# A change to a kernel

A Trainium2 kernel in Tile for eight cores. Each change is traced through the code before it is run; then its result is given, and at the end why.

## The inputs

From the reference program:

~~~python
D_MODEL = 1024
BATCH = 1
SEQ = 2048
DEPTH = 1
GDN_HEADS = 8
GDN_HEAD_DIM = 128
GDN_WIDTH = GDN_HEADS * GDN_HEAD_DIM
GDN_CONV = 4
CHUNK = 64
CONV_WIDTH = 1024
SHORT_CONV = 3
MIX_WIDTH = GDN_WIDTH + CONV_WIDTH
EPS = 1e-6
PROJ_SPLITS = (
    3 * GDN_WIDTH,
    GDN_WIDTH,
    GDN_HEADS,
    GDN_HEADS,
    CONV_WIDTH,
    CONV_WIDTH,
    CONV_WIDTH,
    CONV_WIDTH,
)
PROJ_WIDTH = sum(PROJ_SPLITS)
kernel_name = "hybrid_gdn_shortconv_block"
_drawn_inputs = setup_float32
def setup_float32(seed: int = 0) -> dict:
    key = jax.random.key(0)
    ks = jax.random.split(key, 12)
    f32 = jnp.float32
    x = jax.random.normal(ks[0], (BATCH, SEQ, D_MODEL), f32)
    norm_in_w = 1.0 + 0.02 * jax.random.normal(ks[1], (DEPTH, D_MODEL), f32)
    w_in = jax.random.normal(ks[2], (DEPTH, D_MODEL, PROJ_WIDTH), f32) * D_MODEL ** -0.5
    conv_qkv_w = jax.random.normal(ks[3], (DEPTH, GDN_CONV, 3 * GDN_WIDTH), f32) * GDN_CONV ** -0.5
    A_log = jnp.log(jax.random.uniform(ks[4], (DEPTH, GDN_HEADS), f32, minval=1.0, maxval=16.0))
    dt = jnp.exp(jax.random.uniform(ks[5], (DEPTH, GDN_HEADS), f32,
                                    minval=math.log(1e-3), maxval=math.log(1e-1)))
    dt_bias = dt + jnp.log(-jnp.expm1(-dt))
    gdn_norm_w = 1.0 + 0.02 * jax.random.normal(ks[6], (DEPTH, GDN_HEAD_DIM), f32)
    conv_w = jax.random.normal(ks[7], (DEPTH, SHORT_CONV, CONV_WIDTH), f32) * SHORT_CONV ** -0.5
    conv_b = 0.01 * jax.random.normal(ks[8], (DEPTH, CONV_WIDTH), f32)
    w_out = jax.random.normal(ks[9], (DEPTH, MIX_WIDTH, D_MODEL), f32) * MIX_WIDTH ** -0.5
    final_norm_w = 1.0 + 0.02 * jax.random.normal(ks[10], (D_MODEL,), f32)
    return {"x": x, "norm_in_w": norm_in_w, "w_in": w_in, "conv_qkv_w": conv_qkv_w,
            "A_log": A_log, "dt_bias": dt_bias, "gdn_norm_w": gdn_norm_w,
            "conv_w": conv_w, "conv_b": conv_b, "w_out": w_out,
            "final_norm_w": final_norm_w}
def setup_float32(seed=0):
    import zlib
    import numpy as np
    out = dict(_drawn_inputs(seed))
    spreads = {}
    factors = {'norm_in_w': 2.811, 'gdn_norm_w': 7.763, 'conv_b': 8.0, 'final_norm_w': 2.923}
    for name, (base, spread) in spreads.items():
        noise = np.random.default_rng([zlib.crc32(name.encode()), seed]).standard_normal(out[name].shape)
        drawn = base * np.exp(spread * noise) if base else spread * noise
        out[name] = jnp.asarray(drawn.astype(out[name].dtype))
    for name, factor in factors.items():
        out[name] = (out[name] * factor).astype(out[name].dtype)
    return out
def setup_inputs():
    return {k: jnp.asarray(v).astype(jnp.bfloat16) for k, v in setup_float32(0).items()}
~~~

## The kernel

This version passes the check below.

~~~python
from concourse import mybir
import concourse.bass as bass
from concourse.kernels.custom_comms.operand import DstId, remote_transfer
from concourse.libnrt import PhysicalAddress, get_dma_mask_from_physical, logical_to_physical_core_id
BF = mybir.dt.bfloat16
F32 = mybir.dt.float32
I32 = mybir.dt.int32
AF = mybir.ActivationFunctionType
OP = mybir.AluOpType
GROUPS = [list(range(8))]
EPS = 1e-6
def input_shard_spec():
    return {}
def bc(ap, axis, n):
    u = ap.unsqueeze(axis)
    shp = list(u.shape)
    shp[axis] = n
    return u.to_broadcast(shp)
def kernel(tc, ins, outs):
    nc = tc.nc
    out = outs[0]
    x = ins["x"][0]
    w_in = ins["w_in"][0].rearrange("(k p) c -> p k c", p=128)
    w_out = ins["w_out"][0].rearrange("(k p) c -> p k c", p=128)
    cq = ins["conv_qkv_w"][0]
    cw = ins["conv_w"][0]
    pid = nc.sync.partition_id()
    from contextlib import ExitStack
    with ExitStack() as es:
        cst = es.enter_context(tc.sbuf_pool(name="cst", bufs=1))
        big = es.enter_context(tc.sbuf_pool(name="big", bufs=4))
        wk = es.enter_context(tc.sbuf_pool(name="wk", bufs=2))
        ps = es.enter_context(tc.psum_pool(name="ps", bufs=2))
        def mm(o, l, r, start=True, stop=True, **kw):
            return nc.tensor.matmul(o, lhsT=l, rhs=r, start=start, stop=stop, **kw)
        warm = cst.tile([128, 1], F32, name="warm")
        nc.vector.memset(warm[:], 0.0)
        nc.scalar.activation(out=warm[:], in_=warm[:], func=AF.Sqrt)
        xt = [wk.tile([128, 1024], BF, tag="yt", name="xt0", bufs=1), wk.tile([128, 1024], BF, tag="oz", name="xt1", bufs=1)]
        def loadx(h):
            nc.sync.dma_start(out=xt[h][:], in_=x.rearrange("(s q) d -> s q d", s=4)[2 * h:2 * h + 2, bass.ds(pid * 64, 64), :])
        loadx(0)
        loadx(1)
        COLS = [0, 1024, 2048, 3072, 6160, 5136, 4112, 7184]
        W = [cst.tile([128, 8, 128], BF, name=f"w{i}") for i in range(8)]
        def loadw(i):
            return nc.sync.dma_start(out=W[i][:], in_=w_in[:, :, bass.ds(pid * 128 + COLS[i], 128)])
        loadw(1)
        loadw(0)
        prm = cst.tile([32, 128], BF, name="prm")
        nc.vector.memset(prm[:], 0.0)
        prn = cst.tile([32, 128], BF, name="prn")
        nc.vector.memset(prn[:], 0.0)
        nc.scalar.dma_start(out=prn[0:8, :], in_=ins["norm_in_w"][0].rearrange("(k p) -> k p", p=128))
        nc.scalar.dma_start(out=prn[8:9, :], in_=ins["gdn_norm_w"][:, :])
        nc.sync.dma_start(out=prm[8:20, :], in_=cq[:, :].rearrange("j (b c) -> j b c", b=3)[:, :, bass.ds(pid * 128, 128)])
        nc.sync.dma_start(out=prm[20:23, :], in_=cw[:, bass.ds(pid * 128, 128)])
        nc.sync.dma_start(out=prm[23:24, :], in_=ins["conv_b"][:, bass.ds(pid * 128, 128)])
        wab = cst.tile([128, 8, 16], BF, name="wab")
        nc.scalar.dma_start(out=wab[:], in_=w_in[:, :, 4096:4112])
        dtb = cst.tile([128, 8], BF, name="dtb")
        nc.scalar.dma_start(out=dtb[:], in_=ins["dt_bias"][:, :].to_broadcast([128, 8]))
        alg = cst.tile([128, 8], BF, name="alg")
        nc.scalar.dma_start(out=alg[:], in_=ins["A_log"][:, :].to_broadcast([128, 8]))
        def order(inst, dep, sync=True):
            tc.add_manual_dep(inst.ins, dep.ins.name, mybir.DependencyInfo(mybir.DependencyClass.Sync if sync else mybir.DependencyClass.NoSync, mybir.DependencyReason.DATA), reason="order")
        ET = mybir.EngineType
        man = ExitStack()
        man.enter_context(tc.manual_schedule(engines={ET.PE, ET.DVE, ET.Activation}))
        ji = cst.tile([128, 128], I32, name="ji")
        ii = cst.tile([128, 128], I32, name="ii")
        nc.gpsimd.iota(ji[:], [[0, 128]], base=0, channel_multiplier=1)
        nc.gpsimd.iota(ii[:], [[1, 128]], base=0, channel_multiplier=0)
        xi = cst.tile([128, 128], I32, name="xi")
        nc.vector.tensor_tensor(out=xi[:], in0=ji[:], in1=ii[:], op=OP.bitwise_xor)
        pairi = cst.tile([128, 128], I32, name="pairi")
        identf = cst.tile([128, 128], F32, name="identf")
        nc.vector.tensor_tensor(out=identf[:], in0=ji[:], in1=ii[:], op=OP.is_equal)
        ident = cst.tile([128, 128], BF, name="ident")
        nc.vector.tensor_copy(out=ident[:], in_=identf[:])
        uincl = cst.tile([128, 128], F32, name="uincl")
        nc.vector.tensor_tensor(out=uincl[:], in0=ji[:], in1=ii[:], op=OP.is_le)
        lstr = cst.tile([128, 128], F32, name="lstr")
        nc.vector.tensor_tensor(out=lstr[:], in0=ji[:], in1=ii[:], op=OP.is_gt)
        negm = cst.tile([128, 128], BF, name="negm")
        nc.vector.tensor_scalar(out=negm[:], in0=lstr[:], scalar1=-1e30, scalar2=None, op0=OP.mult)
        ustr = cst.tile([128, 128], F32, name="ustr")
        nc.vector.tensor_tensor(out=ustr[:], in0=ji[:], in1=ii[:], op=OP.is_lt)
        xu = cst.tile([128, 128], F32, name="xu")
        nc.vector.tensor_tensor(out=xu[:], in0=xi[:], in1=ustr[:], op=OP.mult)
        onef = cst.tile([128, 128], F32, name="onef")
        nc.vector.memset(onef[:], 1.0)
        oneb = cst.tile([128, 1], BF, name="oneb")
        nc.vector.memset(oneb[:], 1.0)
        nh = cst.tile([128, 8], F32, name="nh")
        nc.vector.memset(nh[:], -0.5)
        epst = cst.tile([128, 1], F32, name="epst")
        nc.vector.memset(epst[:], EPS)
        pair = cst.tile([128, 128], F32, name="pair")
        nc.vector.tensor_single_scalar(out=pairi[:], in_=xi[:], scalar=63, op=OP.bitwise_and)
        pair_inst = nc.vector.tensor_scalar(out=pair[:], in0=pairi[:], scalar1=0.0, scalar2=None, op0=OP.is_equal)
        oh = cst.tile([128, 16], BF, name="oh")
        ohi = cst.tile([128, 16], I32, name="ohi")
        nc.vector.tensor_single_scalar(out=ohi[:], in_=xi[:, 0:16], scalar=15, op=OP.bitwise_and)
        nc.vector.tensor_scalar(out=oh[:], in0=ohi[:], scalar1=0.0, scalar2=None, op0=OP.is_equal)
        gv3 = cst.tile([128, 112], F32, name="gv3")
        nc.vector.memset(gv3[:], 0.0)
        def spin(n):
            sp = ps.tile([128, 4, 128], F32, tag="lev", bufs=1, name="spin")
            for _ in range(n):
                mm(sp[:], ident[:], bc(ident[:], 1, 4))
        pn = ps.tile([128, 32], BF, tag="g", name="pn")
        nc.tensor.transpose(pn[:], prn[:], ident[0:32, 0:32])
        nw = cst.tile([128, 16], F32, name="nw")
        gnw = cst.tile([128, 1], F32, name="gnw")
        spin(7)
        ss = cst.tile([128, 2], F32, name="ss")
        rstd = cst.tile([128, 2], F32, name="rstd")
        mine = [cst.tile([128, 2, 8, 64], BF, name=f"mine{h}") for h in range(2)]
        ev = [big.tile([128, 8, 8, 64], BF, tag="big", name=f"ev{s}") for s in range(4)]
        junk = cst.tile([128, 1024], BF, name="junk")
        pg = ps.tile([128, 2, 16], F32, tag="o", bufs=1, name="pg")
        def gather(s, dep=None, ks=slice(0, 8)):
            if dep is not None:
                m = mine[s // 2][0:1, s % 2, 0, 0:1]
                order(nc.gpsimd.tensor_copy(out=m, in_=m), dep)
            dst = ev[s][:, :, ks, :]
            with tc.collective(replica_groups=GROUPS, shared_outs=[dst], sems=1, stream=f"ag{s}{ks.start}") as cc:
                (recv,) = cc.sems
                inc = cc.remote_dma_broadcast_einops(dst.rearrange("p r k t -> p r (k t)"), mine[s // 2][:, s % 2, ks].rearrange("p k t -> p (k t)"), remote_sem=recv, repeat="R p f -> S p R f")
                cc.wait_inc(recv, inc, acquire=[dst])
        pt = [None, None]
        def square(h):
            nc.scalar.activation(out=junk[:], in_=xt[h][:], func=AF.Square, accum_out=ss[:, h:h + 1])
        def rms(h):
            nc.scalar.activation(out=rstd[:, h:h + 1], in_=ss[:, h:h + 1], func=AF.Sqrt, scale=1.0 / 1024, bias=epst[:])
        def rinv(h):
            return nc.vector.reciprocal(out=rstd[:, h:h + 1], in_=rstd[:, h:h + 1])
        xs = [wk.tile([128, 1024], BF, tag="yo", name="xs0", bufs=1), junk]
        def scale(h):
            nc.vector.tensor_scalar(out=xs[h][:], in0=xt[h][:], scalar1=rstd[:, h:h + 1], scalar2=None, op0=OP.mult)
            pt[h] = ps.tile([128, 8, 128], BF, tag="g", name=f"pt{h}")
            for kb in range(8):
                nc.tensor.transpose(pt[h][:, kb, :], xs[h][:, kb * 128:(kb + 1) * 128], ident[:])
        def norm(h, s, ks=slice(0, 8)):
            nc.vector.tensor_tensor(out=mine[h][:, s, ks], in0=pt[h][:, ks, s * 64:s * 64 + 64], in1=bc(nw[:, ks], 2, 64), op=OP.mult)
        square(0)
        rms(0)
        square(1)
        rms(1)
        negA = cst.tile([128, 8], F32, name="negA")
        nc.scalar.activation(out=negA[:], in_=alg[:], func=AF.Exp)
        nc.scalar.activation(out=warm[:], in_=warm[:], func=AF.Softplus)
        rinv(0)
        scale(0)
        nc.vector.tensor_copy(out=nw[:], in_=pn[:, 0:16])
        rsi = rinv(1)
        scale(1)
        for ks in (slice(0, 4), slice(4, 8)):
            norm(0, 0, ks)
            gather(0, None, ks)
        norm(0, 1)
        norm(1, 0)
        norm(1, 1)
        for h in range(2):
            for kb in range(8):
                for s in range(2):
                    mm(pg[s * 64:s * 64 + 64, h, :], mine[h][:, s, kb, :], wab[:, kb, :], start=(kb == 0), stop=(kb == 7))
        E = []
        for l in range(1, 7):
            t = cst.tile([128, 4, 128], BF, name=f"E{l}")
            order(nc.gpsimd.tensor_copy(out=t[:], in_=bc(ident[:], 1, 4)), rsi, False)
            E.append(t)
        UmB = [[cst.tile([128, 4, 128], BF, name=f"Um{l}_{e}") for l in range(1, 7)] for e in range(2)]
        pre = cst.tile([128, 2, 8], F32, name="pre")
        gsend = cst.tile([128, 8, 2, 2], F32, name="gsend")
        gall = cst.tile([128, 8, 2, 2], F32, name="gall")
        nc.vector.tensor_tensor(out=pre[:], in0=pg[:, :, 8:16], in1=bc(dtb[:], 1, 2), op=OP.add)
        nc.scalar.activation(out=pre[:], in_=pre[:], func=AF.Softplus)
        nc.vector.tensor_copy(out=gsend[:, :, :, 0].rearrange("p s h -> p h s"), in_=pg[:, :, 0:8])
        gi = nc.vector.scalar_tensor_tensor(out=gsend[:, :, :, 1].rearrange("p s h -> p h s"), in0=pre[:], scalar=-1.0, in1=bc(negA[:], 1, 2), op0=OP.mult, op1=OP.mult)
        with tc.collective(replica_groups=GROUPS, shared_outs=[gall[:]], sems=1, stream="gate") as cc:
            (recv,) = cc.sems
            inc = cc.remote_dma_broadcast_einops(gall[:].rearrange("p r h k -> p r (h k)"), gsend[:].rearrange("p r h k -> p r (h k)"), remote_sem=recv, rearrange="R P S F -> S P R F")
            cc.wait_inc(recv, inc, acquire=[gall[:]])
        gather(1, gi)
        order(loadw(2), gi)
        loadw(3)
        for i in range(4, 8):
            loadw(i)
        def late_loads(dep):
            fnw2 = cst.tile([128, 512], BF, name="fnw2")
            xr = [cst.tile([128, 512], BF, name=f"xr{q}") for q in range(4)]
            wo = cst.tile([128, 16, 1024], BF, name="wo")
            for i in (2, 3, 0, 1):
                order(nc.sync.dma_start(out=wo[:, 4 * i:4 * i + 4, :], in_=w_out[:, 4 * i:4 * i + 4, :]), dep)
            for hf in range(2):
                pr, sl = slice(hf * 64, hf * 64 + 64), slice(hf * 512, hf * 512 + 512)
                order(nc.sync.dma_start(out=fnw2[pr, :], in_=ins["final_norm_w"][sl].unsqueeze(0).to_broadcast([64, 512])), dep)
                for q in range(4):
                    order(nc.sync.dma_start(out=xr[q][pr, :], in_=x[bass.ds(pid * 64 + q * 512, 64), sl]), dep)
            return fnw2, xr, wo
        gl = []
        for l in range(8):
            t = cst.tile([128, 128], BF, name=f"gge{l}")
            nc.vector.tensor_scalar(out=t[:], in0=xu[:], scalar1=float(2 ** l), scalar2=None, op0=OP.is_ge)
            gl.append(t)
        msk = []
        for l in range(7):
            t = cst.tile([128, 128], BF, name=f"msk{l}")
            nc.vector.tensor_tensor(out=t[:], in0=gl[l][:], in1=gl[l + 1][:], op=OP.subtract)
            msk.append(t)
        for e in range(2):
            for l in range(6):
                order(nc.gpsimd.memset(UmB[e][l][:], 0.0), gi, False)
        beta = cst.tile([128, 16], F32, name="beta")
        gv = gv3[:, 0:16]
        DT = cst.tile([128, 16, 128], BF, name="DT")
        EGB = cst.tile([128, 16, 128], BF, name="EGB")
        eg3 = cst.tile([128, 3, 16], F32, name="eg3")
        gc = cst.tile([128, 16], F32, name="gc")
        exps = []
        par_t = cst.tile([128, 32], F32, name="par_t")
        def genG():
            pgp = ps.tile([128, 2, 2, 4, 2], F32, tag="g", name="pgp")
            for h in range(2):
                for s in range(2):
                    for e in range(2):
                        q = slice(s * 64, s * 64 + 64)
                        mm(pgp[e * 64:e * 64 + 64, h, s], identf[:, q], gall[:, e::2, h, :])
            for o in (0, 64, 96):
                nc.vector.tensor_copy(out=gv3[:, o:o + 16].rearrange("p (h s m) -> p h s m", h=2, s=2), in_=pgp[:, :, :, :, 1])
            nc.scalar.activation(out=beta[:].rearrange("p (h s m) -> p h s m", h=2, s=2), in_=pgp[:, :, :, :, 0], func=AF.Tanh, scale=0.5)
            yield
            pgT = ps.tile([112, 128], F32, tag="g", name="pgT")
            mm(pgT[:], gv3[:], uincl[:])
            pgc = ps.tile([128, 3, 16], F32, tag="g", name="pgc")
            mm(pgc[:, 0, :], uincl[:], gv)
            mm(pgc[:, 1, :], lstr[:], gv)
            mm(pgc[:, 2, :], onef[:], gv)
            pp = ps.tile([128, 32], BF, tag="lev", bufs=1, name="pp")
            nc.tensor.transpose(pp[:], prm[:], ident[0:32, 0:32])
            nc.vector.tensor_copy(out=par_t[:], in_=pp[:])
            nc.vector.tensor_scalar(out=gnw[:], in0=nw[:, 8:9], scalar1=float(128.0 ** 0.5), scalar2=None, op0=OP.mult)
            gT = cst.tile([112, 128], BF, name="gT")
            gr = cst.tile([112, 128], F32, name="gr")
            nc.vector.tensor_copy(out=gT[:], in_=pgT[:])
            nc.vector.tensor_tensor(out=gr[64:112], in0=pgT[64:112], in1=gT[64:112], op=OP.subtract)
            nc.vector.tensor_copy(out=gT[64:112], in_=gr[64:112])
            nc.vector.tensor_tensor(out=gT[96:112], in0=gr[96:112], in1=gT[96:112], op=OP.subtract)
            nc.vector.tensor_scalar(out=gc[:], in0=pgc[:, 0, :], scalar1=-1.0, scalar2=None, op0=OP.mult)
            exps.append(nc.scalar.activation(out=eg3[:], in_=pgc[:], func=AF.Exp))
            yield
            for sb in range(4):
                cs = slice(sb * 4, sb * 4 + 4)
                pe = ps.tile([128, 4, 128], F32, tag="g", name="pe")
                pm = ps.tile([128, 4, 128], F32, tag=["lev", "levtr", "S", "o"][sb], bufs=1, name="pm")
                for n in range(4):
                    c = sb * 4 + n
                    mm(pe[:, n, :], oh[0:112, c:c + 1].to_broadcast([112, 128]), gT[:])
                for n in range(4):
                    c = sb * 4 + n
                    mm(pm[:, n, :], oh[0:112, c:c + 1].to_broadcast([112, 128]), gT[:], start=True, stop=False)
                    mm(pm[:, n, :], ident[:], negm[:], start=False, stop=True)
                exps.append(nc.scalar.activation(out=EGB[:, cs, :], in_=pe[:], func=AF.Exp))
                for n in range(4):
                    c = sb * 4 + n
                    exps.append(nc.scalar.activation(out=DT[:, c, :], in_=pm[:, n, :], func=AF.Exp, bias=gc[:, c:c + 1]))
                if sb == 0:
                    nc.vector.tensor_scalar(out=beta[:], in0=beta[:], scalar1=0.5, scalar2=0.5, op0=OP.mult, op1=OP.add)
                yield
        def silu(out, in_):
            act = nc.scalar.activation(out=out, in_=in_, func=AF.Silu)
            for e in exps:
                order(act, e, False)
        Sf = cst.tile([128, 128], F32, name="Sf")
        mixo = [None] * 4
        mixc = [None] * 4
        allo = [cst.tile([128, 8, 64], BF, name=f"allo{q}") for q in range(4)]
        allc = [cst.tile([128, 8, 64], BF, name=f"allc{q}") for q in range(4)]
        def mixslice(m, sb):
            m[sb] = wk.tile([128, 8, 64], BF, name="mixo" if m is mixo else "mixc")
            return m[sb][:].rearrange("p s t -> p (s t)")
        proj_last = [None]
        def cqw(b, j):
            return par_t[:, 8 + j * 3 + b:9 + j * 3 + b]
        def cww(j):
            return par_t[:, 20 + j:21 + j]
        cbb = par_t[:, 23:24]
        def proj(blk, sb, res):
            p = ps.tile([128, 512], F32, tag="proj", name="pj")
            res.append(p)
            for kb in range(8):
                proj_last[0] = mm(p[:], W[blk][:, kb, :], ev[sb][:, :, kb, :], start=(kb == 0), stop=(kb == 7))
                if kb % 2 == 1:
                    yield
        prevP = [None, None, None]
        prevC = [None]
        Sb_prev = [None]
        st = [dict() for _ in range(4)]
        def genA(sb):
            d = st[sb]
            kq = d["kq"] = wk.tile([128, 4, 2, 128], BF, name="kq")
            kT = d["kT"] = wk.tile([128, 4, 128], BF, name="kT")
            vT = d["vT"] = wk.tile([128, 4, 128], BF, name="vT", bufs=1)
            dst = [kq[:, :, 1, :], kT[:], vT[:]]
            for b in (1, 0, 2):
                r = []
                yield from proj(b, sb, r)
                P = wk.tile([128, 515], BF, name=f"P{b}")
                if sb == 0:
                    nc.gpsimd.memset(P[:, 0:3], 0.0)
                else:
                    nc.gpsimd.tensor_copy(out=P[:, 0:3], in_=prevP[b][:, 512:515])
                prevP[b] = P
                if sb == 0:
                    nc.vector.tensor_copy(out=P[:, 3:515], in_=r[0][:])
                else:
                    nc.scalar.activation(out=P[:, 3:515], in_=r[0][:], func=AF.Copy)
                t = [wk.tile([128, 512], BF, name=f"t{j}") for j in range(4)]
                if sb > 0:
                    nc.scalar.activation(out=t[3][:], in_=r[0][:], func=AF.Copy, scale=cqw(b, 3))
                for j in range(4 if sb == 0 else 3):
                    nc.vector.tensor_scalar(out=t[j][:], in0=P[:, j:j + 512], scalar1=cqw(b, j), scalar2=None, op0=OP.mult)
                    if j % 2 == 1:
                        yield
                nc.vector.tensor_tensor(out=t[0][:], in0=t[0][:], in1=t[1][:], op=OP.add)
                nc.vector.tensor_tensor(out=t[2][:], in0=t[2][:], in1=t[3][:], op=OP.add)
                yield
                nc.vector.tensor_tensor(out=t[0][:], in0=t[0][:], in1=t[2][:], op=OP.add)
                silu(dst[b], t[0][:].rearrange("p (n t) -> p n t", n=4))
                yield
        def genZ(sb):
            r = []
            yield from proj(3, sb, r)
            sz = st[sb]["sz"] = wk.tile([128, 512], BF, name="sz")
            silu(sz[:], r[0][:])
            yield
        def par(t, l, odd):
            b = 2 ** l
            return t.rearrange("p n (m e b) -> p n m e b", e=2, b=b)[:, :, :, odd, :]
        def genP(sb):
            d = st[sb]
            kq, kT, vT = d["kq"], d["kT"], d["vT"]
            cs = slice(sb * 4, sb * 4 + 4)
            qT = kq[:, :, 1, :]
            k2 = wk.tile([128, 4, 128], BF, tag="sq", name="k2")
            q2 = wk.tile([128, 4, 128], BF, tag="sq", name="q2")
            nc.scalar.activation(out=k2[:], in_=kT[:], func=AF.Square)
            nc.vector.tensor_tensor(out=q2[:], in0=qT, in1=qT, op=OP.mult)
            qd = wk.tile([128, 4, 128], BF, name="qd")
            nc.gpsimd.tensor_tensor(out=qd[:], in0=qT, in1=EGB[:, cs, :], op=OP.mult)
            yield
            pss = ps.tile([128, 8], F32, tag="g", name="pss")
            for n in range(4):
                mm(pss[:, n:n + 1], k2[:, n, :], oneb[:])
                mm(pss[:, 4 + n:5 + n], q2[:, n, :], oneb[:])
            sq = wk.tile([128, 4], F32, name="sqq", bufs=3)
            nc.vector.tensor_scalar(out=sq[:], in0=pss[:, 4:8], scalar1=EPS, scalar2=128.0 * 128.0 * EPS, op0=OP.add, op1=OP.mult)
            sk = wk.tile([128, 4], F32, name="sk")
            nc.vector.tensor_scalar(out=sk[:], in0=pss[:, 0:4], scalar1=EPS, scalar2=None, op0=OP.add)
            rk = wk.tile([128, 4], F32, name="rk")
            nc.gpsimd.tensor_tensor(out=rk[:], in0=sk[:], in1=nh[:, 0:4], op=OP.pow)
            vk = wk.tile([128, 4, 2, 128], BF, name="vk")
            UAK = wk.tile([128, 4, 3, 128], BF, name="UAK", bufs=3)
            yield
            rc = wk.tile([128, 4], F32, name="rc")
            nc.vector.reciprocal(out=rc[:], in_=sk[:])
            cn = wk.tile([128, 4], F32, name="cn")
            cnb = wk.tile([128, 4], BF, name="cnb")
            ce = wk.tile([128, 4], F32, name="ce")
            cv = wk.tile([128, 4], F32, name="cv")
            nc.vector.scalar_tensor_tensor(out=cnb[:], in0=rc[:], scalar=-1.0, in1=beta[:, cs], op0=OP.mult, op1=OP.mult)
            pcb = ps.tile([128, 4, 128], F32, tag="g", name="pcb")
            for n in range(4):
                mm(pcb[:, n, :], cnb[:, n:n + 1].to_broadcast([128, 128]), ident[:])
            nc.vector.scalar_tensor_tensor(out=cn[:], in0=rc[:], scalar=-1.0, in1=beta[:, cs], op0=OP.mult, op1=OP.mult)
            nc.vector.tensor_tensor(out=ce[:], in0=cn[:], in1=eg3[:, 0, cs], op=OP.mult)
            yield
            nc.vector.tensor_tensor(out=kq[:, :, 0, :], in0=pcb[:], in1=kT[:], op=OP.mult)
            yield
            for n2 in range(2):
                pkk = ps.tile([128, 2, 2, 128], F32, tag="g", name="pkk")
                for m in range(2):
                    n = n2 * 2 + m
                    mm(pkk[:, m], kT[:, n, :], kq[:, n])
                uak = nc.vector.tensor_tensor(out=UAK[:, n2 * 2:n2 * 2 + 2, 0:2, :], in0=pkk[:], in1=bc(DT[:, sb * 4 + n2 * 2:sb * 4 + n2 * 2 + 2, :], 2, 2), op=OP.mult)
                yield
            order(nc.vector.tensor_tensor(out=cv[:], in0=rk[:], in1=beta[:, cs], op=OP.mult), uak, False)
            Um = [wk.tile([128, 4, 128], BF, tag="sq", name="Um0")] + UmB[sb % 2]
            R = wk.tile([128, 4, 128], BF, name="R")
            T = wk.tile([128, 4, 128], BF, name="T")
            nc.vector.tensor_tensor(out=Um[0][:], in0=UAK[:, :, 0, :], in1=bc(msk[0][:], 1, 4), op=OP.mult)
            nc.vector.tensor_tensor(out=R[:], in0=Um[0][:], in1=bc(ident[:], 1, 4), op=OP.add)
            for l in range(1, 7):
                nc.gpsimd.tensor_tensor(out=par(Um[l][:], l, 1), in0=par(UAK[:, :, 0, :], l, 1), in1=bc(msk[l][:].rearrange("p (m e b) -> p m e b", e=2, b=2 ** l)[:, :, 1, :], 1, 4), op=OP.mult)
            yield
            nc.vector.transpose(out=T[:].rearrange("p a b -> p (a b)"), in_=R[:].rearrange("p a b -> p (a b)"))
            ptk = ps.tile([128, 2, 4, 128], BF, tag="g", name="ptk")
            for n in range(4):
                nc.tensor.transpose(ptk[:, 0, n, :], kT[:, n, :], ident[:])
                nc.tensor.transpose(ptk[:, 1, n, :], vT[:, n, :], ident[:])
            yield
            for n in range(4):
                nc.scalar.activation(out=UAK[:, n, 2, :], in_=ptk[:, 0, n, :], func=AF.Copy, scale=eg3[:, 1, sb * 4 + n:sb * 4 + n + 1])
                nc.scalar.activation(out=vk[:, n, 1, :], in_=ptk[:, 0, n, :], func=AF.Copy, scale=ce[:, n:n + 1])
                nc.scalar.activation(out=vk[:, n, 0, :], in_=ptk[:, 1, n, :], func=AF.Copy, scale=cv[:, n:n + 1])
                if n % 2 == 1:
                    yield
            d.update(UAK=UAK, vk=vk, qd=qd, R=R, T=T, Um=Um, sq=sq)
        def genI(sb):
            d = st[sb]
            UAK, vk, qd, R, T, Um = (d[x] for x in ("UAK", "vk", "qd", "R", "T", "Um"))
            for l in range(1, 7):
                b = 2 ** l
                nb = 64 // b
                Et = E[l - 1]
                pe_ = ps.tile([128, 4, nb, b], F32, tag="lev", bufs=1, name="pe_")
                for n in range(4):
                    mm(pe_[:, n], Um[l][:, n, :], par(T[:], l, 0)[:, n])
                idb = bc(ident[:].rearrange("p (m e b) -> p m e b", e=2, b=b)[:, :, 0, :], 1, 4)
                nc.vector.tensor_tensor(out=par(Et[:], l, 0), in0=pe_[:], in1=idb, op=OP.add)
                yield
                ptr = ps.tile([128, 2, 4, nb, b], F32, tag="levtr", bufs=1, name="ptr")
                for n in range(4):
                    if l < 6:
                        mm(ptr[:, 1, n], R[:, n, :], par(Et[:], l, 0)[:, n])
                for n in range(4):
                    mm(ptr[:, 0, n], Et[:, n, :], par(R[:], l, 1)[:, n])
                if l < 6:
                    nc.scalar.activation(out=par(T[:], l, 0).rearrange("p n m b -> p (n m) b"), in_=ptr[:, 1].rearrange("p n m b -> p (n m) b"), func=AF.Copy)
                nc.scalar.activation(out=par(R[:], l, 1).rearrange("p n m b -> p (n m) b"), in_=ptr[:, 0].rearrange("p n m b -> p (n m) b"), func=AF.Copy)
                yield
            uw = wk.tile([128, 4, 2, 128], BF, name="uw")
            for n2 in range(2):
                puw = ps.tile([128, 2, 2, 128], F32, tag="g", name="puw")
                for m in range(2):
                    n = n2 * 2 + m
                    mm(puw[:, m], R[:, n, :], vk[:, n])
                nc.scalar.activation(out=uw[:, n2 * 2:n2 * 2 + 2], in_=puw[:], func=AF.Copy)
                yield
            QM = wk.tile([128, 4, 2, 128], BF, name="QM")
            for n2 in range(2):
                pqm = ps.tile([128, 2, 2, 128], F32, tag="g", name="pqm")
                s2 = slice(n2 * 2, n2 * 2 + 2)
                for m in range(2):
                    n = n2 * 2 + m
                    mm(pqm[:, m], uw[:, n, 1, :], UAK[:, n, 1:3, :], start=True, stop=False)
                    mm(pqm[:, m, 0], ident[:], qd[:, n, :], start=False, stop=True)
                nc.scalar.activation(out=QM[:, s2], in_=pqm[:], func=AF.Copy)
                yield
            d.update(uw=uw, QM=QM)
        def genC(sb):
            d = st[sb]
            UAK, uw, QM = d["UAK"], d["uw"], d["QM"]
            po = ps.tile([128, 4, 128], F32, tag="o", bufs=1, name="po")
            for n in range(4):
                c = sb * 4 + n
                Sb = Sb_prev[0]
                if c < 15:
                    pS = ps.tile([128, 128], F32, tag="S", bufs=1, name="pS")
                    mm(pS[:], UAK[:, n, 2, :], uw[:, n, 0, :], start=True, stop=(c == 0))
                    Sn = wk.tile([128, 128], BF, name="Sn")
                    if c == 0:
                        nc.vector.tensor_copy(out=Sn[:], in_=pS[:])
                        nc.vector.tensor_copy(out=Sf[:], in_=pS[:])
                    else:
                        mm(pS[:], QM[:, n, 1, :], Sb[:], start=False, stop=True)
                        nc.vector.scalar_tensor_tensor(out=Sf[:], in0=Sf[:], scalar=eg3[:, 2, c:c + 1], in1=pS[:], op0=OP.mult, op1=OP.add)
                        nc.scalar.activation(out=Sn[:], in_=Sf[:], func=AF.Copy)
                    Sb_prev[0] = Sn
                mm(po[:, n, :], uw[:, n, 0, :], UAK[:, n, 1, :], start=True, stop=(c == 0))
                if c > 0:
                    mm(po[:, n, :], Sb[:], QM[:, n, 0, :], start=False, stop=True)
                yield
            sz = d["sz"]
            o2 = wk.tile([128, 4, 128], BF, tag="sq", name="o2")
            nc.scalar.activation(out=o2[:], in_=po[:], func=AF.Square)
            oz = wk.tile([128, 512], BF, name="oz", bufs=1)
            nc.vector.scalar_tensor_tensor(out=oz[:], in0=po[:].rearrange("p a b -> p (a b)"), scalar=gnw[:], in1=sz[:], op0=OP.mult, op1=OP.mult)
            yield
            pso = ps.tile([128, 8], F32, tag="g", name="pso")
            for n in range(4):
                mm(pso[:, n:n + 1], o2[:, n, :], oneb[:])
            mo = wk.tile([128, 4], F32, name="mo")
            nc.vector.tensor_tensor(out=mo[:], in0=pso[:, 0:4], in1=d["sq"][:], op=OP.add)
            yield
            rob = wk.tile([128, 4], BF, name="rob")
            nc.gpsimd.tensor_tensor(out=rob[:], in0=mo[:], in1=nh[:, 0:4], op=OP.pow)
            yield
            pro = ps.tile([128, 512], F32, tag="g", name="pro")
            for n in range(4):
                mm(pro[:, n * 128:n * 128 + 128], rob[:, n:n + 1].to_broadcast([128, 128]), ident[:])
            nc.vector.tensor_tensor(out=mixslice(mixo, sb), in0=pro[:], in1=oz[:], op=OP.mult)
            yield
            a2a(allo[sb], mixo[sb], f"ao{sb}")
        def genD(sb):
            r = []
            yield from proj(4, sb, r)
            hc = wk.tile([128, 512], BF, name="hc", bufs=1)
            nc.scalar.activation(out=hc[:], in_=r[0][:], func=AF.Copy)
            yield from proj(5, sb, r)
            C = wk.tile([128, 514], BF, name="C")
            if sb == 0:
                nc.gpsimd.memset(C[:, 0:2], 0.0)
            else:
                nc.gpsimd.tensor_copy(out=C[:, 0:2], in_=prevC[0][:, 512:514])
            prevC[0] = C
            nc.vector.tensor_tensor(out=C[:, 2:514], in0=r[1][:], in1=hc[:], op=OP.mult)
            yield
            t = [wk.tile([128, 512], BF, name=f"ct{j}", tag=f"t{j}") for j in range(3)]
            nc.vector.tensor_scalar(out=t[0][:], in0=C[:, 0:512], scalar1=cww(0), scalar2=cbb, op0=OP.mult, op1=OP.add)
            nc.vector.tensor_scalar(out=t[1][:], in0=C[:, 1:513], scalar1=cww(1), scalar2=None, op0=OP.mult)
            yield
            nc.vector.tensor_scalar(out=t[2][:], in0=C[:, 2:514], scalar1=cww(2), scalar2=None, op0=OP.mult)
            nc.vector.tensor_tensor(out=t[0][:], in0=t[0][:], in1=t[1][:], op=OP.add)
            yield
            nc.vector.tensor_tensor(out=t[0][:], in0=t[0][:], in1=t[2][:], op=OP.add)
            yield from proj(6, sb, r)
            y = wk.tile([128, 512], BF, name="y", bufs=1)
            nc.vector.tensor_tensor(out=y[:], in0=r[2][:], in1=t[0][:], op=OP.mult)
            yield from proj(7, sb, r)
            szc = wk.tile([128, 512], BF, name="szc", bufs=1)
            silu(szc[:], r[3][:])
            nc.vector.tensor_tensor(out=mixslice(mixc, sb), in0=y[:], in1=szc[:], op=OP.mult)
            yield
            a2a(allc[sb], mixc[sb], f"ac{sb}")
        def a2a(dst, src, name):
            with tc.collective(replica_groups=GROUPS, shared_outs=[dst[:]], sems=1, stream=name) as cc:
                (recv,) = cc.sems
                inc = cc.remote_dma_broadcast_einops(dst[:], src[:], remote_sem=recv, rearrange="R P S F -> S P R F")
                cc.wait_inc(recv, inc, acquire=[dst[:]])
        def send_rank0(ogs, yos, name):
            with tc.collective(replica_groups=GROUPS, shared_outs=[og[:] for og in ogs], sems=1, stream=name) as cc:
                (recv,) = cc.sems
                for arm in tc.SwitchCoreId([mybir.EngineType.Pool], n=512):
                    rank = arm.logical % 8
                    phys = [logical_to_physical_core_id(arm.logical - rank + r, arm.node_id_4, trn_type="TRN2") for r in range(8)]
                    masks = [get_dma_mask_from_physical(p, phys[0]) for p in phys]
                    pa = PhysicalAddress.from_phys(phys[0])
                    for og, yo in zip(ogs, yos):
                        cc.remote_dma_fused([remote_transfer(dst_ids=[DstId(rid=pa.rid, pnc=pa.pnc)], dma_engine_mask=masks[rank], remote_sem=recv.sem, src=yo[:], dst=og[:, rank, :])])
                    if rank == 0:
                        cc.wait_inc(recv, len(ogs) * sum(m.bit_count() for m in masks), acquire=[og[:] for og in ogs])
        def rms_scale(total_ap):
            s2 = wk.tile([128, 1], F32, name="s2")
            nc.vector.tensor_scalar(out=s2[:], in0=total_ap, scalar1=1.0 / 1024, scalar2=EPS, op0=OP.mult, op1=OP.add)
            s3 = wk.tile([128, 1], F32, name="s3")
            nc.gpsimd.tensor_tensor(out=s3[:], in0=s2[:], in1=nh[:, 0:1], op=OP.pow)
            return s3
        po_q, yo_q = [None] * 4, [None] * 4
        def genOm(q):
            p = po_q[q] = ps.tile([128, 512], F32, tag="proj", name="pout")
            mm(p[:], ident[:], xr[q][:], start=True, stop=False)
            for src, base in ((allc[q], 8), (allo[q], 0)):
                for r in range(8):
                    for hf in range(2):
                        mm(p[hf * 64:hf * 64 + 64, :], src[:, r, :], wo[:, base + r, hf * 512:hf * 512 + 512], start=False, stop=(base == 0 and r == 7))
                    if r % 2 == 1:
                        yield
        def genOp(q):
            yt = po_q[q]
            s1 = wk.tile([128, 1], F32, name="s1")
            nc.scalar.activation(out=junk[:, 0:512], in_=yt[:], func=AF.Square, accum_out=s1[:])
            yield
            pt1 = ps.tile([128, 1], F32, tag="g", name="pt1")
            mm(pt1[:], pair[:], s1[:])
            s3 = rms_scale(pt1[:])
            yield
            yo = yo_q[q] = wk.tile([128, 512], BF, tag=("yo", "yt")[q % 2], name=f"yo{q}", bufs=1)
            nc.vector.scalar_tensor_tensor(out=yo[:], in0=yt[:], scalar=s3[:], in1=fnw2[:], op0=OP.mult, op1=OP.mult)
            yield
        def store(q, og):
            for hf in range(2):
                nc.sync.dma_start(out=out[0, q * 512:q * 512 + 512, hf * 512:hf * 512 + 512].rearrange("(r p) d -> p r d", p=64), in_=og[hf * 64:hf * 64 + 64, :, :])
        def genOs(*qs):
            ogs = [big.tile([128, 8, 512], BF, tag="big", name=f"ogq{q}") for q in qs]
            send_rank0(ogs, [yo_q[q] for q in qs], f"ogq{qs[0]}")
            with tc.If(pid == 0):
                for q, og in zip(qs, ogs):
                    store(q, og)
            yield
        def run(*gens):
            live = [[g, 0, n] for g, n in gens]
            while live:
                live.sort(key=lambda e: (e[1] + 0.5) / e[2])
                e = live[0]
                try:
                    next(e[0])
                    e[1] += 1
                except StopIteration:
                    live.remove(e)
        def seq(*gs):
            for g in gs:
                yield from g
        nA, nZ, nB, nC, nD, nO, nG = 27, 5, 26, 8, 23, 11, 5
        g, a = genG(), genA(0)
        for who in "aaggaaaaggggaaaaaa":
            next(g if who == "g" else a, None)
        for _ in a:
            pass
        man.close()
        gather(2, proj_last[0])
        fnw2, xr, wo = late_loads(proj_last[0])
        gather(3, proj_last[0])
        nP, nI = 10, 16
        run((genP(0), nP), (seq(genA(1), genZ(0), genD(0)), nA + nZ + nD))
        run((genI(0), nI), (genP(1), nP), (seq(genA(2), genZ(1)), nA + nZ))
        run((genC(0), nC), (genI(1), nI), (genP(2), nP), (seq(genA(3), genZ(2), genD(1)), nA + nZ + nD))
        run((genC(1), nC), (genI(2), nI), (genP(3), nP), (seq(genZ(3), genD(2)), nZ + nD))
        run((genC(2), nC), (genI(3), nI), (genD(3), nD))
        run((genC(3), nC), (seq(genOm(0), genOp(0)), nO))
        run((seq(genOm(1), genOp(1), genOm(2), genOs(0, 1), genOp(2), genOm(3), genOs(2), genOp(3), genOs(3)), 1))
~~~

## The check

Each version is built for the chip and then run in the instruction-level simulator with its race detector on. The run must end, and the outputs must be finite and agree with the reference within bounds. A version can fail by a data race, a semaphore race, a deadlock, NaN or inf, wrong values, a read of memory that it has not written, or a refusal by the build. The simulator fills memory that was never written with NaN and refuses most reads of bytes that still belong to an earlier tile. Tile gives a tile its slot at its first write; tiles of one tag take their slots in the order in which the code first writes them, while other ready work may be reordered; a deadlock over slots is found when the kernel is built.

## Change 1, to the kernel above

~~~diff
--- before.py
+++ after.py
@@ -595,7 +595,7 @@
                 yield from g
         nA, nZ, nB, nC, nD, nO, nG = 27, 5, 26, 8, 23, 11, 5
         g, a = genG(), genA(0)
-        for who in "aaggaaaaggggaaaaaa":
+        for who in "aagaagggggaaaaaaaa":
             next(g if who == "g" else a, None)
         for _ in a:
             pass
~~~

### Trace

1. The diff has one hunk, the interleave string. "aaggaaaaggggaaaaaa" becomes "aagaagggggaaaaaaaa". It alters only the order in which pieces of `genG` and `genA(0)` are traced, inside the `manual_schedule` span covering PE, DVE and Activation. Touched through those generators: PSUM tags `g`, `lev`, `levtr`, `S`, `o`, `proj`; SBUF `gv3`, `par_t`, `gT`, `gc`, `eg3`, `EGB`, `DT`, `beta`, `P1`, `t0..t3`, `kT`; and the list `exps`.

2. Does each generator still get as many steps? Old g: 2+4 = 6; new g: 1+5 = 6. `genG` yields after `beta` Tanh, after the `eg3` Exp, and once per `sb`, so 6. The sixth step ends with DT for sb=3 traced; only loop exit remains, with no instruction after it. Old a: 2+4+6 = 12; new a: 2+2+8 = 12, and `for _ in a: pass` drains the rest. Nothing is lost.

3. Steps of `genA(0)` for b=1: a1..a4 are the four yields in `proj` (kb pairs 0-1, 2-3, 4-5, 6-7). a5 traces the P memset, the P copy and t0, t1; a6 traces t2, t3; a7 the two adds; a8 the final add and `silu`. New order: a1 a2 g1 a3 a4 g2 g3 g4 g5 g6 a5 a6 a7 a8 and on.

4. Is `par_t` read before it is written? The reader is `scalar1=cqw(b, j)` at a5. The writer is `nc.vector.tensor_copy(out=par_t[:], in_=pp[:])` in g2. In the new string only a3 and a4 precede g2, and those are matmuls on `W[1]` and `ev[0]`. With three a's moved ahead, a5 would have preceded g2; with two it does not. Writer and reader are both on DVE, writer first, and Tile tracks the read after write.

5. Does `silu` still see every Exp? `exps` receives one entry in g2 and five per sb, 21 in all. a8 comes after g6, so `for e in exps` covers all 21. Those Exps precede Silu in the ACT order, so the NoSync edges point backwards and form no cycle.

6. PE order by hand: proj kb 0-3, eight `pgp` matmuls, proj kb 4-7, then pgT, pgc, pp, then pe/pm for sb 0..3, then proj for b=0. The pgT matmul needs `gv3`, copied by DVE from `pgp` in g1; no DVE work of `genA` comes before it. Proj kb 4-7 need `ev[0]` and `W[1]`, which kb 0-3 needed too, in whole-tile terms for W; the `ks=slice(4, 8)` gather is traced before the gate collective that `pgp` waits on. No wait points at later work.

7. Slots of tag `g` (2): ..., pgp, pgT, pgc, pe0..pe3, an order unchanged because genA takes none. pgT needs the slot of `pt1`, read by `norm(1, ...)` earlier. pgc takes pgp's slot after the gv3 copies and Tanh. pe0 needs pgT's last reader, the `gr` subtract; pe1 needs `gc` and the `eg3` Exp; pe2 needs the EGB Exp of sb 0. Each is earlier in its engine's list.

8. Single-slot tags: pp takes `lev` after spin; pm0 takes it after the `par_t` copy on DVE. pm1, pm2, pm3 take levtr, S, o; `o` held pg, whose readers `pre` and `gsend` came before. Bank total is 2+1+1+1+1+2 = 8, unchanged.

9. Tag `proj`: pj for b=1 is now complete through g2..g6 and unread until a5. Does anything there ask for a third slot? `genG` uses no `proj` slot, and b=0 takes the second. b=2 comes after the P copy of b=1. No cycle.

10. Is the accumulating group in pj disturbed by the interleaved `pgp` writes with start set? The Trainium skill's PSUM page says a first-flag matmul clears bits only in its own bank and the quadrants it writes. pgp lives in another tile, hence another bank, and the original also placed pgp between kb 3 and kb 4. Accumulation survives.

11. DVE and ACT neighbours: `gT`, `gr`, `gc` now run without P work after them until a5; `beta` scaling at g3 follows Tanh from g1. The Pool memset of `P[:, 0:3]` moves later in trace and has no input; the t0 read waits on it through Tile.

12. `proj_last[0]` is read after the drain and still names the last b=2 matmul, so `gather(2, ...)` and `late_loads` keep their edge.

13. Weighing: no operand, shape or slot order changes, and no reader moved ahead of its writer. The riskiest access is a5's `cqw` read of `par_t`, closed by the `par_t` copy in g2 preceding it. The forecast is a pass.

Verdict before the run: it passes the check (chance of passing: 95 in 100).

### Result

The version passed the check.

## Why change 1 passed

A near version read memory that it had not written, or went out of bounds:

~~~text
concourse.bass_interp.WorkerFailure: Worker process crashed during simulation: 1 (exit code 1), 2 (exit code 1), 3 (exit code 1), 4 (exit code 1), 5 (exit code 1), 6 (exit code 1), 7 (exit code 1), 8 (exit code 1)
Worker 1 raised RuntimeError: Attempt to read data for sbuf tensor EGB_372 (id: 92) accessed memory that's uninitialized
(The other workers' errors are in this exception's `raised`, and on stderr.)
~~~

From that version to this one:

~~~diff
--- before.py
+++ after.py
@@ -596,5 +596,5 @@
         nA, nZ, nB, nC, nD, nO, nG = 27, 5, 26, 8, 23, 11, 5
         g, a = genG(), genA(0)
-        for who in "aagaaggggaaaaaaaa":
+        for who in "aagaagggggaaaaaaaa":
             next(g if who == "g" else a, None)
         for _ in a:
~~~

The easiest break is the count of `g` letters in the string. `genG` is advanced only by `next(g if who == "g" else a, None)`; the loop `for _ in a:` drains `a` alone, and no later `run(...)` includes `g`. `genG` yields six times: after the Tanh, after the `eg3` Exp, and once for each of four `sb`. The sixth `next` is what traces sb 3, which writes `EGB[:, cs, :]` and `DT[:, c, :]` for chunks 12 to 15.

The new string "aagaagggggaaaaaaaa" has 1+5 = 6 g's, so sb 3 is emitted. The near version's "aagaaggggaaaaaaaa" has 1+4 = 5, so chunks 12 to 15 of `EGB` are never written. Its message, an uninitialized read of `EGB_372`, fits that. The message does not name the instruction, but the only reader of `EGB` in the code is `qd` in `genP`, `in1=EGB[:, cs, :]`, and `genP(3)` is the call that reads chunks 12 to 15.

The order holds too: g2 writes `par_t` before a5 reads it through `cqw`, and a8, the first `silu`, comes after g6, so all 21 entries of `exps` exist. The rules come from the code, and the message confirms the first.

The trace in hindsight. The forecast was right. Step 2 decided it: six g's before and after, and the sixth `next` traces `DT` for sb 3, with nothing lost. The near version's run confirms how much that count matters. Step 4 is loose where it says that only a3 and a4 precede g2: a1 to a4 all do, and all four are matmuls. Recounted: 12 a's in each string, 21 Exps, 8 `pgp` matmuls, 8 PSUM banks, and `g` slots alternating so that pgT follows pt1 and pgc follows pgp. Step 13 names the `par_t` read as the riskiest access, which is a genuine risk and closed by g2, though the near run failed on the step count instead. The pass settles the slot and engine-order doubts of steps 6 to 9 for the build and the simulator; no run on a chip is shown.

To carry over. When a string drives generators by hand, count each letter against that generator's yields and see which generator is drained afterwards; then check that each value is traced by its writer before the step that reads it.
